# A change to a kernel

A Trainium2 kernel in raw Bass for eight cores. Each change is traced through the code before it is run; then its result is given, and at the end why.

## The reference

~~~python
import math
import jax, jax.numpy as jnp
from jax import lax
import numpy as np
D_MODEL = 1024
BATCH = 4
SEQ = 4096
DEPTH = 1
D_MIX = D_MODEL
W_A = D_MIX // 2
W_B = D_MIX - W_A
CHUNK = 128
HEADS_A = 8
DH_A = W_A // HEADS_A
SPATIAL_INIT_STD = 0.02
S5_GROUP = 16
S5_GROUPS = W_B // S5_GROUP
S5_STATE = 64
DT_MIN = 1e-3
DT_MAX = 1e-1
N_EXPERT_GROUPS = 4
EXPERTS_PER_GROUP = 8
TOP_K = 2
D_EXPERT = 256
PLE_DIM = 256
EPS = 1e-6
kernel_name = "hymba_gmlp_s5_hmoe_block"
def rmsnorm(x, g):
    xf = x.astype(jnp.float32)
    y = xf * lax.rsqrt(jnp.mean(xf * xf, axis=-1, keepdims=True) + EPS)
    return (y * g.astype(jnp.float32)).astype(x.dtype)
def gmlp_mixer(u, v, sgu_gain, w_s, b_s):
    bsz, seq, _ = u.shape
    u = jax.nn.gelu(u)
    v = rmsnorm(jax.nn.gelu(v), sgu_gain)
    v = v.reshape(bsz, seq // CHUNK, CHUNK, HEADS_A, DH_A)
    mask = jnp.tril(jnp.ones((CHUNK, CHUNK), dtype=v.dtype))
    z = jnp.einsum('hts,bcshd->bcthd', w_s * mask, v) + b_s.T[None, None, :, :, None]
    return u * z.reshape(bsz, seq, W_A)
def s5_mixer(s, a_re, a_im, log_dt, b_re, b_im, c_re, c_im, d_skip, w_glu, b_glu):
    dtype = s.dtype
    f32 = jnp.float32
    bsz, seq, _ = s.shape
    sf = s.astype(f32)
    lam = lax.complex(a_re.astype(f32), a_im.astype(f32))
    dt = jnp.exp(log_dt.astype(f32))[:, None]
    a_bar = jnp.exp(lam * dt)
    b_mat = lax.complex(b_re.astype(f32), b_im.astype(f32))
    b_bar = ((a_bar - 1.0) / lam)[..., None] * b_mat
    ug = sf.reshape(bsz, seq, S5_GROUPS, S5_GROUP).astype(jnp.complex64)
    bu = jnp.einsum('gpc,bsgc->bsgp', b_bar, ug)
    a_seq = jnp.broadcast_to(a_bar, bu.shape)
    def combine(left, right):
        a_l, b_l = left
        a_r, b_r = right
        return a_r * a_l, a_r * b_l + b_r
    _, states = lax.associative_scan(combine, (a_seq, bu), axis=1)
    c_mat = lax.complex(c_re.astype(f32), c_im.astype(f32))
    y = jnp.einsum('gcp,bsgp->bsgc', c_mat, states).real.reshape(bsz, seq, W_B)
    y = jax.nn.gelu(y + d_skip.astype(f32) * sf)
    gl = y @ w_glu.astype(f32) + b_glu.astype(f32)
    out = gl[..., :W_B] * jax.nn.sigmoid(gl[..., W_B:])
    return out.astype(dtype)
def hier_moe(xn, w_coarse, b_coarse, w_fine, b_fine, w_gate_e, w_up_e, w_down_e):
    bsz, seq, d = xn.shape
    n = bsz * seq
    xt = xn.reshape(n, d)
    xf = xt.astype(jnp.float32)
    pc = jax.nn.softmax(xf @ w_coarse.astype(jnp.float32) + b_coarse.astype(jnp.float32), axis=-1)
    g_sel = jnp.argmax(pc, axis=-1)
    p_g = jnp.max(pc, axis=-1)
    lf_all = jnp.einsum('nd,gde->nge', xf, w_fine.astype(jnp.float32)) + b_fine.astype(jnp.float32)
    lf = jnp.take_along_axis(lf_all, g_sel[:, None, None], axis=1)[:, 0]
    pf = jax.nn.softmax(lf, axis=-1)
    top_v, top_i = lax.top_k(pf, TOP_K)
    top_w = top_v / jnp.sum(top_v, axis=-1, keepdims=True) * p_g[:, None]
    comb_e = jnp.sum(jax.nn.one_hot(top_i, EXPERTS_PER_GROUP, dtype=jnp.float32) * top_w[..., None], axis=1)
    comb = (jax.nn.one_hot(g_sel, N_EXPERT_GROUPS, dtype=jnp.float32)[:, :, None] * comb_e[:, None, :]).astype(xt.dtype)
    y = jnp.zeros((n, d), dtype=xt.dtype)
    for g in range(N_EXPERT_GROUPS):
        h = jax.nn.silu(jnp.einsum('nd,edf->nef', xt, w_gate_e[g])) * jnp.einsum('nd,edf->nef', xt, w_up_e[g])
        y = y + jnp.einsum('nef,efd->nd', h * comb[:, g, :, None], w_down_e[g])
    return y.reshape(bsz, seq, d)
def setup_inputs(seed: int = 0) -> dict:
    key = jax.random.key(seed)
    ks = iter(jax.random.split(key, 40))
    L, D = DEPTH, D_MODEL
    G, P, C = S5_GROUPS, S5_STATE, S5_GROUP
    NG, EPG, F = N_EXPERT_GROUPS, EXPERTS_PER_GROUP, D_EXPERT
    nrm = lambda shape, std: jax.random.normal(next(ks), shape, jnp.float32) * std
    gain = lambda shape: 1.0 + nrm(shape, 0.02)
    n_idx = jnp.arange(P, dtype=jnp.float32)
    return {
        "x": nrm((BATCH, SEQ, D), 1.0),
        "p": nrm((L, BATCH, SEQ, PLE_DIM), 1.0),
        "norm1": gain((L, D)),
        "w_in": nrm((L, D, 2 * W_A + W_B), D ** -0.5),
        "sgu_norm": gain((L, W_A)),
        "w_spatial": nrm((L, HEADS_A, CHUNK, CHUNK), SPATIAL_INIT_STD),
        "b_spatial": gain((L, HEADS_A, CHUNK)),
        "a_re": -0.5 + nrm((L, G, P), 0.01),
        "a_im": math.pi * n_idx[None, None, :] + nrm((L, G, P), 0.01),
        "log_dt": jax.random.uniform(next(ks), (L, G), jnp.float32, math.log(DT_MIN), math.log(DT_MAX)),
        "b_re": nrm((L, G, P, C), (2 * C) ** -0.5),
        "b_im": nrm((L, G, P, C), (2 * C) ** -0.5),
        "c_re": nrm((L, G, C, P), (2 * P) ** -0.5),
        "c_im": nrm((L, G, C, P), (2 * P) ** -0.5),
        "d_skip": nrm((L, W_B), 1.0),
        "w_glu": nrm((L, W_B, 2 * W_B), W_B ** -0.5),
        "b_glu": nrm((L, 2 * W_B), 0.02),
        "out_norm_a": gain((L, W_A)),
        "out_norm_b": gain((L, W_B)),
        "w_out": nrm((L, D_MIX, D), D_MIX ** -0.5),
        "norm2": gain((L, D)),
        "w_coarse": nrm((L, D, NG), D ** -0.5),
        "b_coarse": nrm((L, NG), 0.01),
        "w_fine": nrm((L, NG, D, EPG), D ** -0.5),
        "b_fine": nrm((L, NG, EPG), 0.01),
        "w_gate_e": nrm((L, NG, EPG, D, F), D ** -0.5),
        "w_up_e": nrm((L, NG, EPG, D, F), D ** -0.5),
        "w_down_e": nrm((L, NG, EPG, F, D), F ** -0.5),
        "norm3": gain((L, D)),
        "w_ple_gate": nrm((L, D, D), D ** -0.5),
        "w_ple_proj": nrm((L, PLE_DIM, D), PLE_DIM ** -0.5),
        "final_norm": gain((D,)),
    }
def reference(x, p, norm1, w_in, sgu_norm, w_spatial, b_spatial, a_re, a_im, log_dt,
              b_re, b_im, c_re, c_im, d_skip, w_glu, b_glu, out_norm_a, out_norm_b,
              w_out, norm2, w_coarse, b_coarse, w_fine, b_fine, w_gate_e, w_up_e,
              w_down_e, norm3, w_ple_gate, w_ple_proj, final_norm):
    h = x
    for i in range(DEPTH):
        hn = rmsnorm(h, norm1[i])
        proj = hn @ w_in[i]
        u = proj[..., :W_A]
        v = proj[..., W_A:2 * W_A]
        s = proj[..., 2 * W_A:]
        o_a = gmlp_mixer(u, v, sgu_norm[i], w_spatial[i], b_spatial[i])
        o_b = s5_mixer(s, a_re[i], a_im[i], log_dt[i], b_re[i], b_im[i], c_re[i], c_im[i],
                       d_skip[i], w_glu[i], b_glu[i])
        mix = jnp.concatenate([rmsnorm(o_a, out_norm_a[i]), rmsnorm(o_b, out_norm_b[i])], axis=-1)
        h = h + mix @ w_out[i]
        h = h + hier_moe(rmsnorm(h, norm2[i]), w_coarse[i], b_coarse[i], w_fine[i], b_fine[i],
                         w_gate_e[i], w_up_e[i], w_down_e[i])
        gate = jax.nn.sigmoid(rmsnorm(h, norm3[i]) @ w_ple_gate[i])
        h = h + gate * (p[i] @ w_ple_proj[i])
    return rmsnorm(h, final_norm)
~~~

## The kernel

This version passes the check below. Parts that the changes do not touch are left out, as marked.

~~~python
import math
import numpy as np
import ml_dtypes
from contextlib import ExitStack
import concourse.bass as bass
import concourse.mybir as mybir
# ... lines 7 to 21 stand in the diff
def _is_psum_key(k):
    if isinstance(k, tuple):
        k = k[0]
    return isinstance(k, str) and k.startswith("ps")
class Op:
    __slots__ = ("eng", "fn", "deps", "signal", "seq", "is_dma", "slot", "target", "idx")
class V:
    def __init__(self, ap, keys):
        self.ap = ap
        self.keys = tuple(keys) if isinstance(keys, (list, tuple)) else (keys,)
    def __getitem__(self, idx):
        return V(self.ap[idx], self.keys)
    def rk(self, *keys):
        return V(self.ap, keys)
    def re(self, pattern, **kw):
        return V(self.ap.rearrange(pattern, **kw), self.keys)
    def bc(self, shape):
        return V(self.ap.broadcast_to(list(shape)), self.keys)
    def us(self, d):
        return V(self.ap.unsqueeze(d), self.keys)
class Prog:
    def __init__(self, nc):
        self.nc = nc
        self.ops = []
# ... lines 46 to 53 stand in the diff
    def tile(self, shape, dtype, key=None, es=None):
        self.uid += 1
        name = f"t{self.uid}"
        t = (es or self.es).enter_context(self.nc.sbuf_tensor(name, list(shape), dtype))
        return V(t[:], key or name)
    def ptile(self, shape, dtype, key=None, es=None):
        self.uid += 1
        name = f"p{self.uid}"
        t = (es or self.es).enter_context(self.nc.psum_tensor(name, list(shape), dtype))
        return V(t[:], key or name)
    def _s(self, k):
        s = self.st.get(k)
# ... lines 66 to 72 stand in the diff
        op.signal = False
        op.seq = 0
        op.is_dma = is_dma
        op.idx = len(self.ops)
        deps = set(extra_deps)
# ... lines 78 to 93 left out
        for k in pwrites:
            s = self._s(k)
            if s["r"]:
                s["war"] = list(s["r"]) + list(s["w"])
                s["r"] = []
                s["w"] = []
            deps.update(s["war"])
# ... lines 101 to 116 stand in the diff
        self.ops.append(op)
        return op
    def barrier(self):
        deps = set(self.last.values()) | set(self.dmas_since_barrier)
# ... lines 121 to 127 stand in the diff
        ops = self.ops
        def skip_same(dop, op):
            return dop.eng == op.eng and (not op.is_dma) and (dop.eng == "pe" or not SAME_ENG_WAIT)
        for op in ops:
            for d in op.deps:
# ... lines 133 to 136 left out
        cnt = {}
# ... lines 138 to 143 left out
        dsem = [self.es.enter_context(nc.semaphore(f"dsem{i}")) for i in range(N_DMA_SEMS)]
        streams = {e: [op for op in ops if op.eng == e] for e in engs}
        def run(eng_name, eng):
            waited = {}
            for op in streams[eng_name]:
                need = {}
                for d in op.deps:
                    dop = ops[d]
                    if dop.is_dma:
                        key = ("d", dop.slot)
                        val = dop.target
                    else:
                        if skip_same(dop, op):
                            continue
                        key = ("e", dop.eng)
                        val = dop.seq
                    if val > need.get(key, 0):
                        need[key] = val
                if op.is_dma:
                    key = ("d", op.slot)
                    val = op.target - 16
                    if val > need.get(key, 0):
                        need[key] = val
                for key, val in need.items():
                    if waited.get(key, 0) >= val:
                        continue
                    waited[key] = val
                    sem = dsem[key[1]] if key[0] == "d" else sems[key[1]]
                    eng.wait_ge(sem, val)
                if op.fn is None:
                    continue
                ins = op.fn(eng)
                if op.is_dma:
                    ins.then_inc(dsem[op.slot], 16)
                elif op.signal:
                    ins.then_inc(sems[op.eng], 1)
# ... lines 180 to 197 left out
        reads = []
# ... lines 199 to 203 left out
        return dict(reads=reads, writes=list(out.keys))
# ... lines 205 to 207 left out
    def tt(self, out, a, b, op, eng="dve", pw=False):
        self.add(eng, lambda e: e.tensor_tensor(out=out.ap, in0=a.ap, in1=b.ap, op=op), **self._rw(out, (a, b), pw))
    def ts(self, out, a, s1, op0, s2=None, op1=None, eng="dve", pw=False):
        kw = {}
        if op1 is not None:
            kw["op1"] = op1
        self.add(eng, lambda e: e.tensor_scalar(out=out.ap, in0=a.ap, scalar1=self._a(s1), scalar2=self._a(s2), op0=op0, **kw),
                 **self._rw(out, (a, s1, s2), pw))
    def stt(self, out, a, s, b, op0, op1, pw=False):
        self.add("dve", lambda e: e.scalar_tensor_tensor(out=out.ap, in0=a.ap, scalar=self._a(s), in1=b.ap, op0=op0, op1=op1),
                 **self._rw(out, (a, s, b), pw))
    def actf(self, out, a, func, scale=None, bias=None, accum=None, pw=False):
        kw = {}
        if scale is not None:
            kw["scale"] = self._a(scale)
        if bias is not None:
            kw["bias"] = self._a(bias)
        rw = self._rw(out, (a, scale, bias), pw)
        if accum is not None:
            kw["accum_out"] = accum.ap
            rw.setdefault("writes", [])
            rw["writes"] = list(rw["writes"]) + list(accum.keys)
        self.add("act", lambda e: e.activation(out=out.ap, in_=a.ap, func=func, **kw), **rw)
    def cp(self, out, a, eng="dve", pw=False):
        if eng == "act":
            self.add("act", lambda e: e.copy(out=out.ap, in_=a.ap), **self._rw(out, (a,), pw))
        else:
            self.add(eng, lambda e: e.tensor_copy(out=out.ap, in_=a.ap), **self._rw(out, (a,), pw))
    def mm(self, out, lhsT, rhs, start, stop):
        self.add("pe", lambda e: e.matmul(out.ap, lhsT=lhsT.ap, rhs=rhs.ap, start=start, stop=stop),
                 reads=list(lhsT.keys) + list(rhs.keys), pwrites=list(out.keys))
    def tr(self, out, a, ident):
        self.add("pe", lambda e: e.transpose(out=out.ap, in_=a.ap, identity=ident.ap),
                 reads=list(a.keys) + list(ident.keys), pwrites=list(out.keys))
    def scan(self, out, d0, d1, init):
        self.add("dve", lambda e: e.tensor_tensor_scan(out=out.ap, data0=d0.ap, data1=d1.ap, initial=self._a(init),
                                                        op0=ALU.mult, op1=ALU.add),
# ... lines 245 to 259 stand in the diff
        for s_ in reversed(range(ns)):
# ... lines 261 to 267 stand in the diff
        I[name] = nc.dram_tensor(name, list(shape), dt, kind="ExternalInput").ap()
    din("x", [NTOK, 1024]); din("xprev", [NTOK, 1024]); din("p", [NTOK, 256])
    din("w_in", [1024, 1536]); din("w_glu", [512, 1024]); din("w_out", [1024, 1024])
    din("w_pg", [1024, 1024]); din("w_pp", [256, 1024])
    din("wg", [32, 1024, 256]); din("wu", [32, 1024, 256]); din("wd", [32, 256, 1024])
    din("wr", [1024, 36]); din("br", [1, 36])
    din("gvec", [6, 1024])
    din("bsp", [128, 512]); din("wsT", [8, 128, 128]); din("maskS", [128, 128]); din("gT", [128, 8])
# ... lines 276 to 289 stand in the diff
    P.cp(identb, ident)
    gbc = P.tile([128, 1024], F32, "gbc")
    mixTb = P.tile([128, 4, NTOK], BF16, "mixTb")
    def load_gain(row, n=1024, col0=0):
        P.dma(gbc[:, 0:n], I["gvec"][row:row + 1, col0:col0 + n].partition_broadcast(128).rearrange("p a n -> p (a n)"))
# ... lines 295 to 298 left out
        P.tt(out, tmp, nhalf, ALU.pow, eng="pool")
    def norm_tm(src, dst_bf, scratch, ss, tmp, rstd, lo_bf=None, xf=None):
        P.actf(scratch, src, AF.Square, accum=ss)
# ... lines 302 to 308 left out
    es_p1 = ExitStack()
    es_a = ExitStack()
    sm = lambda shape, key=None, dt=F32: P.tile(shape, dt, key, es=es_a)
    NSEG = 64
    NCH = 128
    rho = P.tile([128, 16], F32, "rho", es=es_a)
    Rr = P.tile([128, 16, NSEG], F32, "Rr", es=es_a); Ri = P.tile([128, 16, NSEG], F32, "Ri", es=es_a)
    QTp = P.tile([128, 32, 2, 128], BF16, "QTp", es=es_a)
    MT = P.tile([128, 32, 128], BF16, "MT", es=es_a)
    PT = P.tile([128, 16, 2, 128], BF16, "PT", es=es_a)
# ... lines 319 to 330 left out
    ctmp = [sm([128, 2048]) for _ in range(4)]
# ... lines 332 to 341 left out
    def newt(shape=(128, 16)):
# ... lines 343 to 347 left out
        P.tt(orr, t1, t2, ALU.subtract, pw=True); P.tt(oi, t3, t4, ALU.add, pw=True)
# ... lines 349 to 364 left out
        m2_ = newt(); P.stt(m2_, bb, -float(bit), mneg, ALU.mult, ALU.add); mneg = m2_
# ... lines 366 to 378 left out
    cc = [1.0] + [(-1.0) ** k / math.factorial(2 * k) for k in range(1, 8)]
# ... lines 380 to 386 left out
    for _ in range(4):
# ... lines 388 to 406 left out
        sh = (128, 16, n)
# ... lines 408 to 417 left out
    m2 = newt(); P.tt(t1, A8r, A8r, ALU.mult); P.tt(t2, A8i, A8i, ALU.mult); P.tt(m2, t1, t2, ALU.add)
# ... lines 419 to 427 left out
        sh = (128, 16, n)
# ... lines 429 to 431 left out
    S4 = (128, 16, 8, 16)
# ... lines 433 to 447 left out
    with ExitStack() as es_sp:
# ... lines 449 to 458 left out
        for q2 in range(8):
            pt_ = ps_t[q2 % 2]
            for k_ in range(2):
                gp = q2 * 2 + k_
                for ri, pn in ((0, PNr), (1, PNi)):
# ... lines 464 to 488 stand in the diff
    P.dma(bglu_bc, I["bglu"].partition_broadcast(128).rearrange("p a n -> p (a n)"))
    dsk_bc = P.tile([128, 512], F32, "dsk_bc", es=es_a)
    P.dma(dsk_bc, I["gvec"][5:6, 512:1024].partition_broadcast(128).rearrange("p a n -> p (a n)"))
    gob_bc = P.tile([128, 512], F32, "gob_bc", es=es_a)
    P.dma(gob_bc, I["gvec"][4:5, 512:1024].partition_broadcast(128).rearrange("p a n -> p (a n)"))
# ... lines 494 to 508 left out
    xst = [P.tile([128, 1024], F32, f"xst{i}", es=es_a) for i in range(2)]
# ... lines 510 to 520 left out
    es_ps = ExitStack()
# ... lines 522 to 530 left out
    def A_front(blk):
        main = blk >= 2
        src = I["x"] if main else I["xprev"]
        t0 = (blk % 2) * 1024
        zb = Zb2[blk % 2]; ub = Ub2[blk % 2]
        for half in range(2):
            for tl in range(4):
# ... lines 538 to 543 stand in the diff
                P.actf(xnb[tl], xs_, AF.Copy, scale=srs[k])
            for rnd in range(2):
                for dq in range(4):
                    dc = rnd * 4 + dq
                    for tl in range(4):
                        P.tr(psN_q(dq)[:, tl * 128:(tl + 1) * 128], xnb[tl][:, dc * 128:(dc + 1) * 128], identb)
                for dq in range(4):
                    dc = rnd * 4 + dq
# ... lines 552 to 630 left out
        for ct in range(4):
# ... lines 632 to 652 left out
        for ct in range(4):
# ... lines 654 to 668 left out
    A_out(2, 0)
    A_level1(3, halves=(1,))
    A_out(2, 1)
    A_out(3, 0)
# ... lines 673 to 690 stand in the diff
    Winu = Winuv[:, :, 0:512].rk("Winu"); Winv = Winuv[:, :, 512:1024].rk("Winv")
    P.dma(Winu, I["w_in"][:, 0:512].rearrange("(c p) f -> p c f", p=128), q="pool")
    P.dma(Winv, I["w_in"][:, 512:1024].rearrange("(c p) f -> p c f", p=128), q="pool")
    Wout = P.tile([128, 8, 1024], BF16, "Wout", es=es_b)
# ... lines 695 to 717 left out
    es_ps = ExitStack()
# ... lines 719 to 732 left out
        for dc in range(8):
# ... lines 734 to 737 left out
        for dc in range(8):
            P.mm(psU[t % 2], xnTt[t % 2][:, dc, :], Winu[:, dc, :], dc == 0, dc == 7)
        for dc in range(8):
# ... lines 741 to 748 left out
        for hh in range(8):
# ... lines 750 to 757 left out
        for ct in range(4):
# ... lines 759 to 762 left out
    def b_s7(t):
        cols = slice(t * 128, (t + 1) * 128)
        for hh in range(2):
            o = psD[:, hh * 512:(hh + 1) * 512]
            for kk in range(8):
                lhs = mTa[t % 2][:, kk, :] if kk < 4 else mixTb[:, kk - 4, cols]
                P.mm(o, lhs, Wout[:, kk, hh * 512:(hh + 1) * 512], kk == 0, kk == 7)
        P.tt(h_tm[:, t, :].rk(("h", t)), xsb2[t % 2], psD, ALU.add)
    pipeline(16, [b_s0, b_s1, b_s1b, b_s2, b_s3, b_s4, b_s5, b_s6, b_s6b, b_s7])
    P.barrier()
# ... lines 773 to 804 stand in the diff
    wrh = P.tile([128, 8, 36], BF16, "wrh", es=es_n); wrl = P.tile([128, 8, 36], BF16, "wrl", es=es_n)
    P.cp(wrh, wrf); P.tt(wrl, wrf, wrh, ALU.subtract)
    def ringn(n, shape, dt, name):
# ... lines 808 to 814 stand in the diff
    psH = [P.ptile([128, 8, 128], BF16, f"psH{i}", es=es_ps) for i in range(2)]
    psLo = [P.ptile([128, 8, 128], BF16, f"psLo{i}", es=es_ps) for i in range(2)]
# ... lines 817 to 843 stand in the diff
    pipeline(16, [n_s0, n_s1, n_s2, n_s2b, n_s3])
# ... lines 845 to 949 stand in the diff
    sq3 = P.tile([128, 1024], BF16, "sq3", es=es_3)
    NS3 = 3
    ss3 = [ring3(NS3, [128, 1], F32, f"ss3{j}_") for j in range(2)]
    st3 = [ring3(NS3, [128, 1], F32, f"st3{j}_") for j in range(2)]
    sr3 = [ring3(NS3, [128, 1], F32, f"sr3{j}_") for j in range(2)]
    es_ps = ExitStack()
    psT3 = P.ptile([128, 8, 128], BF16, "psT3", es=es_ps)
    psP3 = P.ptile([128, 8, 128], BF16, "psP3", es=es_ps)
    psGt = [P.ptile([128, 1024], F32, f"psGt{i}", es=es_ps) for i in range(2)]
# ... lines 959 to 971 stand in the diff
            P.tr(psP3[:, kk, :], pbf[t % 2][:, kk * 128:(kk + 1) * 128], identb)
    def c_s1b(t):
        P.cp(x3T[t % 2], psT3, eng="dve")
        P.cp(pTt[t % 2], psP3[:, 0:2, :], eng="act")
    def c_s2(t):
        for hh in range(2):
            for dc in range(8):
                P.mm(psGt[t % 2][:, hh * 512:(hh + 1) * 512], x3T[t % 2][:, dc, :], Wpg[:, dc, hh * 512:(hh + 1) * 512], dc == 0, dc == 7)
        for hh in range(2):
            for kk in range(2):
                P.mm(psPp[:, hh * 512:(hh + 1) * 512], pTt[t % 2][:, kk, :], Wpp[:, kk, hh * 512:(hh + 1) * 512], kk == 0, kk == 1)
    def c_s3(t):
        P.actf(gts[t % 2], psGt[t % 2], AF.Sigmoid)
        P.tt(gts[t % 2], gts[t % 2], psPp, ALU.mult)
        P.tt(hk_(t), hk_(t), gts[t % 2], ALU.add)
    def c_s4(t):
        P.actf(sq3, hk_(t), AF.Square, accum=ss3[1][t % NS3])
        rstd_from_ss(ss3[1][t % NS3], 1024, st3[1][t % NS3], sr3[1][t % NS3])
# ... lines 990 to 996 stand in the diff
    P.emit(final_wait_keys=["OUT"])
    return nc
def _host_consts():
    c = {}
    c["ident"] = np.eye(128, dtype=np.float32)
    s = np.arange(128)
    c["maskS"] = (s[:, None] <= s[None, :]).astype(np.float32)
    i_of = s // 16
# ... lines 1005 to 1010 stand in the diff
def _pgc(a):
    return np.ascontiguousarray(a.reshape(16, 2, 64, 16).transpose(1, 2, 0, 3).reshape(128, 256))
def make_in_maps(inputs):
    f = lambda k: np.asarray(inputs[k], dtype=np.float32)
# ... lines 1015 to 1039 left out
    for c in range(8):
        b, half = c // 2, c % 2
        m = dict(shared)
        m["x"] = np.ascontiguousarray(x[b, half * NTOK:(half + 1) * NTOK])
        m["xprev"] = np.ascontiguousarray(x[b, 0:NTOK]) if half == 1 else np.zeros((NTOK, 1024), np.float32)
# ... lines 1045 to 1053 stand in the diff
def kernel(**inputs):
    results = run(inputs)
    out = np.zeros((4, 4096, 1024), np.float32)
    for c in range(8):
        b, half = c // 2, c % 2
        out[b, half * NTOK:(half + 1) * NTOK] = results[c]["out"]
    return out
~~~

## The check

Each version is built for the chip and then run in the instruction-level simulator with its race detector on. The run must end, and the outputs must be finite and agree with the reference within bounds. A version can fail by a data race, a semaphore race, a deadlock, NaN or inf, wrong values, a read of memory that it has not written, or a refusal by the build. The simulator fills memory that was never written with NaN and refuses most reads of bytes that still belong to an earlier tile.

## Change 1, to the kernel above

~~~diff
--- before.py
+++ after.py
@@ -7,15 +7,16 @@
 from concourse.bass_utils import run_bass_kernel_spmd
 F32 = mybir.dt.float32
 BF16 = mybir.dt.bfloat16
+I32 = mybir.dt.int32
 AF = mybir.ActivationFunctionType
 ALU = mybir.AluOpType
 SAME_ENG_WAIT = True
-N_DMA_SEMS = 24
-DEBUG = {}
-STOP_AFTER = None
-SUB = None
+N_DMA_SEMS = 44
+DMA_CLS = {"hw": (0, 12), "sw": (12, 12), "cast": (24, 8), "wld": (32, 4), "gat": (36, 4), "yst": (40, 4)}
 NO_HALO = False
-N_EXPERTS_RUN = 32
+NE = 32
+NCHUNK = 63
+WSZ = 128 * 6144
 EPS = 1e-6
 NTOK = 2048
 GELU = AF.Gelu_apprx_tanh
@@ -46,8 +47,8 @@
         self.es = ExitStack()
         self.st = {}
         self.dma_uses = [0] * N_DMA_SEMS
-        self.n_dma = 0
-        self.n_dma_sw = 0
+        self.cls_n = {}
+        self.keep = set()
         self.uid = 0
         self.last = {}
         self.dmas_since_barrier = []
@@ -66,7 +67,7 @@
         if s is None:
             s = self.st[k] = {"w": [], "r": [], "war": []}
         return s
-    def add(self, eng, fn, reads=(), writes=(), pwrites=(), is_dma=False, extra_deps=()):
+    def add(self, eng, fn, reads=(), writes=(), pwrites=(), is_dma=False, extra_deps=(), cls=None):
         op = Op()
         op.eng = eng
         op.fn = fn
@@ -101,16 +102,15 @@
             s["w"].append(op.idx)
         deps.discard(op.idx)
         if is_dma:
-            half = N_DMA_SEMS // 2
-            if eng == "pool":
-                op.slot = half + self.n_dma_sw % half
-                self.n_dma_sw += 1
-            else:
-                op.slot = self.n_dma % half
-                self.n_dma += 1
+            cls = cls or ("sw" if eng == "pool" else "hw")
+            base, cnt = DMA_CLS[cls]
+            k = self.cls_n.get(cls, 0)
+            self.cls_n[cls] = k + 1
+            op.slot = base + k % cnt
             self.dma_uses[op.slot] += 1
             op.target = 16 * self.dma_uses[op.slot]
-            self.dmas_since_barrier.append(op.idx)
+            if cls != "cast":
+                self.dmas_since_barrier.append(op.idx)
         elif fn is not None:
             self.last[eng] = op.idx
         op.deps = deps
@@ -121,7 +121,7 @@
         self.dmas_since_barrier = []
         for e in ("pe", "act", "dve", "pool", "sp"):
             self.add(e, None, extra_deps=deps)
-        self.st = {}
+        self.st = {k: v for k, v in self.st.items() if k in self.keep}
     def emit(self, final_wait_keys=()):
         nc = self.nc
         self.add("sp", None, reads=final_wait_keys)
@@ -245,15 +245,28 @@
                  **self._rw(out, (d0, d1, init), True))
     def recip(self, out, a):
         self.add("dve", lambda e: e.reciprocal(out=out.ap, in_=a.ap), **self._rw(out, (a,), False))
-    def dma(self, out, a, q="sp", pw=False, **kw):
+    def dma(self, out, a, q="sp", pw=False, cls=None, **kw):
         oap = self._a(out)
         iap = self._a(a)
-        reads = list(a.keys) if isinstance(a, V) else []
+        rd = list(a.keys) if isinstance(a, V) else []
         wk = list(out.keys) if isinstance(out, V) else ["OUT"]
-        if pw or not isinstance(out, V):
-            self.add(q, lambda e: e.dma_start(out=oap, in_=iap, **kw), reads=reads, pwrites=wk, is_dma=True)
-        else:
-            self.add(q, lambda e: e.dma_start(out=oap, in_=iap, **kw), reads=reads, writes=wk, is_dma=True)
+        which = dict(pwrites=wk) if (pw or not isinstance(out, V)) else dict(writes=wk)
+        self.add(q, lambda e: e.dma_start(out=oap, in_=iap, **kw), reads=rd, is_dma=True, cls=cls, **which)
+    def gather(self, out, table, idx, cls="gat"):
+        self.add("pool", lambda e: e.indirect_dma_start(out=out.ap, out_offset=None, in_=table.ap,
+                                                        in_offset=bass.IndirectOffsetOnAxis(ap=idx.ap, axis=0)),
+                 reads=list(table.keys) + list(idx.keys), writes=list(out.keys), is_dma=True, cls=cls)
+    def dma_at(self, out, table, sel, size, most, q="sp", cls="wld"):
+        self.uid += 1
+        rname = f"sel{self.uid}"
+        def fn(e):
+            with e.register(rname) as r:
+                e.reg_load(r, sel.ap)
+                v = bass.RuntimeValue.of_register_unchecked(r, min_val=0, max_val=most)
+                ins = e.dma_start(out=out.ap, in_=table.ap[bass.ds(v, size)].rearrange("(p n) -> p n", p=128))
+                e.free_register(e.get_value_cache().lookup(v * 2).val)
+            return ins
+        self.add(q, fn, reads=list(table.keys) + list(sel.keys), writes=list(out.keys), is_dma=True, cls=cls)
 def pipeline(nt, stages):
     ns = len(stages)
     for step in range(nt + ns - 1):
@@ -261,7 +274,7 @@
             t = step - s_
             if 0 <= t < nt:
                 stages[s_](t)
-def build_program(nc, dbg_specs):
+def build_program(nc):
     P = Prog(nc)
     I = {}
     def din(name, shape, dt=F32):
@@ -276,14 +289,23 @@
     din("are", [128, 16]); din("aim", [128, 16]); din("ldt", [128, 16])
     din("bre", [128, 256]); din("bim", [128, 256]); din("cre", [128, 256]); din("cim", [128, 256])
     din("maskM", [128, 128]); din("hmask", [128, 2])
-    din("bglu", [1, 1024]); din("ident", [128, 128])
+    din("bglu", [1, 1024]); din("ident", [128, 128]); din("cst", [128, 384])
     out_d = nc.dram_tensor("out", [NTOK, 1024], F32, kind="ExternalOutput").ap()
-    D = {}
-    for name, shape in dbg_specs.items():
-        D[name] = nc.dram_tensor(name, list(shape), F32, kind="ExternalOutput").ap()
-    def dump(name, v, shape2d=None):
-        if name in D:
-            P.dma(D[name], v)
+    wbf_t = nc.dram_tensor("wbf", [NE * WSZ], BF16, kind="Internal").ap()
+    xnd = V(nc.dram_tensor("xnd", [NTOK, 1024], BF16, kind="Internal").ap(), "xnd")
+    yd_t = nc.dram_tensor("yd", [NCHUNK * 128, 1024], F32, kind="Internal").ap()
+    wkeys = [("wbf", e) for e in range(NE)]
+    P.keep = set(wkeys)
+    casts = []
+    for e in range(NE):
+        casts.append((e, 0, 2048, 8, I["wg"][e].rearrange("(c p) f -> p c f", p=128)))
+        casts.append((e, 2048, 4096, 8, I["wu"][e].rearrange("(c p) f -> p c f", p=128)))
+        casts.append((e, 4096, 6144, 2, I["wd"][e].rearrange("(c p) f -> p c f", p=128)))
+    def cast_next(n):
+        for _ in range(n):
+            if casts:
+                e, c0, c1, cc, src = casts.pop(0)
+                P.dma(V(wbf_t[e * WSZ:(e + 1) * WSZ].rearrange("(p n) -> p n", p=128)[:, c0:c1].rearrange("p (c f) -> p c f", c=cc), ("wbf", e)), src, q="pool", pw=True, cls="cast")
     ident = P.tile([128, 128], F32, "ident")
     identb = P.tile([128, 128], BF16, "identb")
     P.dma(ident, I["ident"])
@@ -464,25 +486,8 @@
                     P.tr(pt_[:, 2 * k_ + ri, :], pn[:, gp].re("p i c -> p (i c)"), ident)
             P.cp(PT[:, q2 * 2:(q2 + 1) * 2].re("p a b c -> p (a b) c"), pt_, eng="act", pw=True)
         P.barrier()
-    def dump_bf(name, v2d, ncols):
-        if name not in D:
-            return
-        for i, c0 in enumerate(range(0, ncols, 2048)):
-            n_ = min(2048, ncols - c0)
-            tmp = ctmp[i % 4][:, 0:n_]
-            P.cp(tmp, v2d[:, c0:c0 + n_])
-            P.dma(D[name][:, c0:c0 + n_], tmp)
-    dump_bf("MT", MT.re("p g c -> p (g c)"), 32 * 128)
-    dump_bf("PT", PT.re("p a b c -> p (a b c)"), 16 * 2 * 128)
-    dump_bf("QT", QTp.re("p a b c -> p (a b c)"), 32 * 2 * 128)
-    if "Rr" in D:
-        P.dma(D["Rr"], Rr.re("p a b -> p (a b)")); P.dma(D["Ri"], Ri.re("p a b -> p (a b)")); P.dma(D["rho"], rho)
     P.barrier()
     es_s.close()
-    if STOP_AFTER == "setup":
-        es_a.close(); es_p1.close()
-        P.emit(final_wait_keys=["OUT"])
-        return nc
     Wglu = P.tile([128, 4, 1024], BF16, "Wglu", es=es_a)
     P.dma(Wglu, I["w_glu"].rearrange("(c p) f -> p c f", p=128), q="pool")
     bglu_bc = P.tile([128, 1024], F32, "bglu_bc", es=es_a)
@@ -538,6 +543,7 @@
                 tt_i = half * 4 + tl
                 xs_ = xst[tt_i % 2]
                 P.dma(xs_, src[t0 + tt_i * 128: t0 + (tt_i + 1) * 128, :])
+                cast_next(3)
                 k = tt_i % 2
                 P.actf(sq_scr, xs_, AF.Square, accum=sst[k])
                 rstd_from_ss(sst[k], 1024, stmp[k], srs[k])
@@ -673,18 +679,7 @@
     A_out(3, 1)
     P.barrier()
     es_ps.close()
-    if "mixTb" in D:
-        mf = xst[0]
-        for ct in range(4):
-            for hh in range(2):
-                P.cp(mf, mixTb[:, ct, hh * 1024:(hh + 1) * 1024])
-                P.dma(D["mixTb"][:, ct * NTOK + hh * 1024: ct * NTOK + (hh + 1) * 1024], mf)
-        P.barrier()
     es_a.close()
-    if STOP_AFTER == "A":
-        es_p1.close()
-        P.emit(final_wait_keys=["OUT"])
-        return nc
     h_tm = P.tile([128, 16, 1024], F32, "h")
     es_b = ExitStack()
     Winuv = P.tile([128, 8, 1024], BF16, "Winuv", es=es_b)
@@ -773,32 +768,21 @@
     es_ps.close()
     es_b.close()
     es_p1.close()
-    if "h1" in D:
-        P.dma(D["h1"].rearrange("(t p) d -> p t d", p=128), h_tm)
-        P.barrier()
-    if STOP_AFTER == "B":
-        P.emit(final_wait_keys=["OUT"])
-        return nc
-    xnT = P.tile([128, 8, NTOK], BF16, "xnT")
     Wpg = P.tile([128, 8, 1024], BF16, "Wpg")
     Wpp = P.tile([128, 2, 1024], BF16, "Wpp")
+    yidx = P.tile([128, 2, 16], I32, "yidx")
+    wts = P.tile([128, 2, 16], F32, "wts")
     es_m = ExitStack()
     load_gain(1)
     br_bc = P.tile([128, 36], F32, "br_bc", es=es_m)
     P.dma(br_bc, I["br"].partition_broadcast(128).rearrange("p a n -> p (a n)"))
+    cst = P.tile([128, 384], F32, "cst", es=es_m)
+    P.dma(cst, I["cst"])
+    P.dma(Wpg, I["w_pg"].rearrange("(c p) f -> p c f", p=128), q="pool")
+    P.dma(Wpp, I["w_pp"].rearrange("(c p) f -> p c f", p=128), q="pool")
     logit = P.tile([128, 16, 36], F32, "logit", es=es_m)
-    comb = P.tile([128, 16, 4, 8], F32, "comb", es=es_m)
-    NB = 3
-    Wg = [P.tile([128, 8, 256], BF16, f"Wg{i}", es=es_m) for i in range(NB)]
-    Wu = [P.tile([128, 8, 256], BF16, f"Wu{i}", es=es_m) for i in range(NB)]
-    Wd = [P.tile([128, 2, 1024], BF16, f"Wd{i}", es=es_m) for i in range(NB)]
-    def load_expert(e):
-        b = e % NB
-        P.dma(Wg[b], I["wg"][e].rearrange("(c p) f -> p c f", p=128), q="pool")
-        P.dma(Wu[b], I["wu"][e].rearrange("(c p) f -> p c f", p=128), q="pool")
-        P.dma(Wd[b], I["wd"][e].rearrange("(c p) f -> p c f", p=128), q="pool")
-    for e in range(min(NB - 1, N_EXPERTS_RUN)):
-        load_expert(e)
+    eid = P.tile([1, 64], I32, "eid", es=es_m)
+    idx = P.tile([128, 64], I32, "idx", es=es_m)
     es_n = ExitStack()
     wrf = P.tile([128, 8, 36], F32, "wrf", es=es_n)
     P.dma(wrf, I["wr"].rearrange("(c p) f -> p c f", p=128))
@@ -808,7 +792,8 @@
         return [P.tile(shape, dt, f"{name}{i}", es=es_n) for i in range(n)]
     xfs = ringn(3, [128, 1024], F32, "xf")
     sq2 = P.tile([128, 1024], BF16, "sq2", es=es_n)
-    xhi = ringn(2, [128, 1024], BF16, "xhi"); xlo = ringn(2, [128, 1024], BF16, "xlo")
+    xhi = ringn(3, [128, 1024], BF16, "xhi"); xlo = ringn(2, [128, 1024], BF16, "xlo")
+    hiTt = ringn(2, [128, 8, 128], BF16, "hiTt")
     loTt = ringn(2, [128, 8, 128], BF16, "loTt")
     ss2 = ringn(3, [128, 1], F32, "ss2_"); st2 = ringn(3, [128, 1], F32, "st2_"); sr2 = ringn(3, [128, 1], F32, "sr2_")
     es_ps = ExitStack()
@@ -817,27 +802,26 @@
     psLG = [P.ptile([128, 512], F32, f"psLG{i}", es=es_ps) for i in range(2)]
     def hk2(t):
         return h_tm[:, t, :].rk(("h", t))
-    def xk2(t):
-        return xnT[:, :, t * 128:(t + 1) * 128].rk(("xnT2", t // 4))
     def n_s0(t):
         P.actf(sq2, hk2(t), AF.Square, accum=ss2[t % 3])
         rstd_from_ss(ss2[t % 3], 1024, st2[t % 3], sr2[t % 3])
     def n_s1(t):
         P.stt(xfs[t % 3], hk2(t), sr2[t % 3], gbc, ALU.mult, ALU.mult)
-        P.cp(xhi[t % 2], xfs[t % 3], eng="act")
-        P.tt(xlo[t % 2], xfs[t % 3], xhi[t % 2], ALU.subtract)
+        P.cp(xhi[t % 3], xfs[t % 3], eng="act")
+        P.dma(V(xnd.ap[t * 128:(t + 1) * 128, :], "xnd"), xhi[t % 3], pw=True)
+        P.tt(xlo[t % 2], xfs[t % 3], xhi[t % 3], ALU.subtract)
     def n_s2(t):
         for dc in range(8):
-            P.tr(psH[t % 2][:, dc, :], xhi[t % 2][:, dc * 128:(dc + 1) * 128], identb)
+            P.tr(psH[t % 2][:, dc, :], xhi[t % 3][:, dc * 128:(dc + 1) * 128], identb)
         for dc in range(8):
             P.tr(psLo[t % 2][:, dc, :], xlo[t % 2][:, dc * 128:(dc + 1) * 128], identb)
     def n_s2b(t):
-        P.add("act", lambda e, t=t: e.copy(out=xk2(t).ap, in_=psH[t % 2].ap), reads=list(psH[t % 2].keys), pwrites=list(xk2(t).keys))
+        P.cp(hiTt[t % 2], psH[t % 2], eng="act")
         P.cp(loTt[t % 2], psLo[t % 2], eng="dve")
     def n_s3(t):
         terms = []
         for dc in range(8):
-            terms += [(xk2(t)[:, dc, :], wrh[:, dc, :]), (xk2(t)[:, dc, :], wrl[:, dc, :]), (loTt[t % 2][:, dc, :], wrh[:, dc, :])]
+            terms += [(hiTt[t % 2][:, dc, :], wrh[:, dc, :]), (hiTt[t % 2][:, dc, :], wrl[:, dc, :]), (loTt[t % 2][:, dc, :], wrh[:, dc, :])]
         for n_, (l_, r_) in enumerate(terms):
             P.mm(psLG[t % 2][:, 0:36], l_, r_, n_ == 0, n_ == len(terms) - 1)
         P.tt(logit[:, t, :], psLG[t % 2][:, 0:36], br_bc, ALU.add, pw=True)
@@ -845,105 +829,156 @@
     P.barrier()
     es_ps.close()
     es_n.close()
-    rt = lambda shape, key=None: P.tile(shape, F32, key, es=es_m)
+    es_r = ExitStack()
+    rt = lambda shape, dt=F32: P.tile(shape, dt, None, es=es_r)
     AXX = mybir.AxisListType.X
     def reduce_x(out, in_, op):
         P.add("dve", lambda e: e.tensor_reduce(out=out.ap, in_=in_.ap, axis=AXX, op=op),
               reads=list(in_.keys), writes=list(out.keys))
+    d4 = cst[:, 0:4]; d8 = cst[:, 4:12]; tcol = cst[:, 12:28]; pcol = cst[:, 28:29]
+    io64 = cst[:, 32:96]; io128 = cst[:, 96:224]; lneg_f = cst[:, 224:352]
+    lneg = rt([128, 128], BF16); P.cp(lneg, lneg_f, eng="act")
+    onesb = rt([128, 128], BF16)
+    P.add("pool", lambda e: e.memset(onesb.ap, 1.0), writes=list(onesb.keys))
+    ones32 = rt([128, 32])
+    P.add("pool", lambda e: e.memset(ones32.ap, 1.0), writes=list(ones32.keys))
+    S4 = (128, 16, 4); S8 = (128, 16, 8)
+    def onehot_max(src, desc, shape, mx):
+        reduce_x(mx, src, ALU.max)
+        ge = rt(list(shape)); P.tt(ge, src, mx.us(2).bc(shape), ALU.is_ge)
+        P.tt(ge, ge, desc.us(1).bc(shape), ALU.mult)
+        mk = rt([128, 16]); reduce_x(mk, ge, ALU.max)
+        oh = rt(list(shape)); P.tt(oh, desc.us(1).bc(shape), mk.us(2).bc(shape), ALU.is_equal)
+        return oh
     lc = logit[:, :, 0:4]
-    mxc = rt([128, 16]); reduce_x(mxc, lc, ALU.max)
-    ec = rt([128, 16, 4]); P.tt(ec, lc, mxc.us(2).bc((128, 16, 4)), ALU.subtract)
-    ohg = rt([128, 16, 4]); P.ts(ohg, ec, 1e30, ALU.mult, s2=1.0, op1=ALU.add)
-    P.ts(ohg, ohg, 0.0, ALU.max, s2=1.0, op1=ALU.min)
+    mxc = rt([128, 16])
+    ohg = onehot_max(lc, d4, S4, mxc)
+    ec = rt([128, 16, 4]); P.tt(ec, lc, mxc.us(2).bc(S4), ALU.subtract)
     P.actf(ec, ec, AF.Exp)
     sec = rt([128, 16]); reduce_x(sec, ec, ALU.add)
     pg = rt([128, 16]); P.recip(pg, sec)
-    lfa = logit[:, :, 4:36].re("p t (g e) -> p t g e", g=4)
-    msk = rt([128, 16, 4, 8]); P.tt(msk, lfa, ohg.us(3).bc((128, 16, 4, 8)), ALU.mult)
-    lf = rt([128, 16, 8])
-    P.tt(lf, msk[:, :, 0, :], msk[:, :, 1, :], ALU.add)
-    P.tt(lf, lf, msk[:, :, 2, :], ALU.add); P.tt(lf, lf, msk[:, :, 3, :], ALU.add)
-    top8 = rt([128, 16, 8])
-    for t in range(16):
-        P.add("dve", lambda e, t=t: e.max(out=top8.ap[:, t, :], in_=lf.ap[:, t, :]),
-              reads=list(lf.keys), pwrites=list(top8.keys))
-    m1 = top8[:, :, 0:1]; m2_ = top8[:, :, 1:2]
-    ef = rt([128, 16, 8]); P.tt(ef, lf, m1.bc((128, 16, 8)), ALU.subtract)
-    P.actf(ef, ef, AF.Exp)
-    mk2 = rt([128, 16, 8]); P.tt(mk2, lf, m2_.bc((128, 16, 8)), ALU.subtract)
-    P.ts(mk2, mk2, 1e30, ALU.mult, s2=1.0, op1=ALU.add)
-    P.ts(mk2, mk2, 0.0, ALU.max, s2=1.0, op1=ALU.min)
-    P.tt(ef, ef, mk2, ALU.mult)
-    den2 = rt([128, 16]); reduce_x(den2, ef, ALU.add)
-    rd2 = rt([128, 16]); P.recip(rd2, den2)
-    P.tt(rd2, rd2, pg, ALU.mult)
-    P.tt(ef, ef, rd2.us(2).bc((128, 16, 8)), ALU.mult)
-    P.tt(comb, ohg.us(3).bc((128, 16, 4, 8)), ef.us(2).bc((128, 16, 4, 8)), ALU.mult)
-    if "comb" in D:
-        P.dma(D["comb"].rearrange("(t p) e -> p t e", p=128), comb.re("p t g e -> p t (g e)"))
-    he = [P.tile([128, 2, 512], BF16, f"he{i}", es=es_m) for i in range(2)]
-    gsb = [P.tile([128, 512], BF16, f"gsb{i}", es=es_m) for i in range(2)]
+    SGE = (128, 16, 4, 8)
+    msk = rt(list(SGE)); P.tt(msk, logit[:, :, 4:36].re("p t (g e) -> p t g e", g=4), ohg.us(3).bc(SGE), ALU.mult)
+    lf = rt(list(S8)); reduce_x(lf, msk.re("p t g e -> p t e g"), ALU.add)
+    m1 = rt([128, 16]); m2 = rt([128, 16])
+    oh1 = onehot_max(lf, d8, S8, m1)
+    lf2 = rt(list(S8)); P.stt(lf2, oh1, -1e30, lf, ALU.mult, ALU.add)
+    oh2 = onehot_max(lf2, d8, S8, m2)
+    q = rt([128, 16]); P.tt(q, m2, m1, ALU.subtract)
+    P.actf(q, q, AF.Exp)
+    M1 = rt(list(SGE)); P.tt(M1, ohg.us(3).bc(SGE), oh1.us(2).bc(SGE), ALU.mult)
+    M2 = rt(list(SGE)); P.tt(M2, ohg.us(3).bc(SGE), oh2.us(2).bc(SGE), ALU.mult)
+    Mb = rt([128, 16, 32], BF16); P.tt(Mb.re("p t (g e) -> p t g e", g=4), M1, M2, ALU.add)
+    cum = rt([128, 16, 32], BF16)
+    P.cp(cum[:, 0, :], Mb[:, 0, :], pw=True)
+    for t in range(1, 16):
+        P.tt(cum[:, t, :], cum[:, t - 1, :], Mb[:, t, :], ALU.add, pw=False)
+    w1d = rt([128, 16]); P.ts(w1d, q, 1.0, ALU.add)
+    P.recip(w1d, w1d)
+    P.tt(wts[:, 0, :], w1d, pg, ALU.mult, pw=True)
+    P.tt(wts[:, 1, :], wts[:, 0, :], q, ALU.mult, pw=True)
     es_ps = ExitStack()
-    psG = [P.ptile([128, 512], F32, f"psG{i}", es=es_ps) for i in range(2)]
-    psUu = [P.ptile([128, 512], F32, f"psUu{i}", es=es_ps) for i in range(2)]
-    psDn = [P.ptile([128, 1024], F32, f"psDn{i}", es=es_ps) for i in range(2)]
-    dn_cnt = [0]
-    def down_tile(e, tb, tl):
-        b = e % NB
-        hb = he[tb % 2]
-        tt_i = tb * 4 + tl
-        pd = psDn[dn_cnt[0] % 2]; dn_cnt[0] += 1
+    psRank = P.ptile([128, 512], F32, "psRank", es=es_ps)
+    psNe = P.ptile([128, 512], F32, "psNe", es=es_ps)
+    psIdx = P.ptile([128, 512], F32, "psIdx", es=es_ps)
+    psEid = P.ptile([128, 512], F32, "psEid", es=es_ps)
+    P.mm(psNe[:, 0:32], onesb, cum[:, 15, :], True, True)
+    P.mm(psRank, lneg, Mb.re("p t e -> p (t e)"), True, False)
+    P.mm(psRank, onesb, cum.re("p t e -> p (t e)"), False, True)
+    MAGIC2 = 12582912.0
+    HB = 63.5 / 128
+    na = rt([128, 32]); P.ts(na, psNe[:, 0:32], 1.0 / 128, ALU.mult, s2=HB, op1=ALU.add)
+    nb = rt([128, 32]); P.ts(nb, na, MAGIC2, ALU.add)
+    nch = rt([128, 32]); P.ts(nch, nb, -MAGIC2, ALU.add)
+    cend = rt([128, 32]); P.scan(cend, ones32, nch, 0.0)
+    cb = rt([128, 32]); P.tt(cb, cend, nch, ALU.subtract)
+    sb_ = rt([128, 32]); P.ts(sb_, cb, 128.0, ALU.mult)
+    eqc = rt([128, 32]); P.ts(eqc, cend, pcol, ALU.is_le)
+    ecol = rt([128, 1]); reduce_x(ecol, eqc, ALU.add)
+    ecolb = rt([128, 1], BF16); P.ts(ecolb, ecol, float(NE - 1), ALU.min)
+    P.mm(psEid[0:1, 0:128], ecolb, identb, True, True)
+    P.ts(eid, psEid[0:1, 0:64], float(WSZ), ALU.mult)
+    slots = rt([128, 16, 32]); P.tt(slots, psRank.re("p (t e) -> p t e", t=16), sb_.us(1).bc((128, 16, 32)), ALU.add)
+    slot = rt([128, 2, 16])
+    for k, Mk in enumerate((M1, M2)):
+        Mf = Mk.re("p t g e -> p t (g e)")
+        P.tt(Mf, Mf, slots, ALU.mult)
+        red = rt([128, 16]); reduce_x(red, Mf, ALU.add)
+        P.cp(slot[:, k, :], red, pw=True)
+    P.cp(yidx, slot)
+    ha = rt([128, 32]); P.ts(ha, slot.re("p k t -> p (k t)"), 1.0 / 128, ALU.mult, s2=-HB, op1=ALU.add)
+    hb = rt([128, 32]); P.ts(hb, ha, MAGIC2, ALU.add)
+    hi_ = rt([128, 32]); P.ts(hi_, hb, -MAGIC2, ALU.add)
+    lo_ = rt([128, 32]); P.stt(lo_, hi_, -128.0, slot.re("p k t -> p (k t)"), ALU.mult, ALU.add)
+    OHlo = rt([128, 32, 128], BF16)
+    OHhi = rt([128, 32, 64], BF16)
+    RH = rt([128, 32, 128], BF16)
+    for qd in range(4):
+        js = slice(qd * 8, (qd + 1) * 8)
+        sh = (128, 8, 64)
+        P.tt(OHhi[:, js, :].rk(("OHhi", qd)), hi_[:, js].us(2).bc(sh), io64.us(1).bc(sh), ALU.is_equal)
+        P.ts(RH[:, js, 0:64].rk(("RH", qd)), OHhi[:, js, :].rk(("OHhi", qd)), pcol, ALU.mult, pw=True)
+        tv = tcol[:, (qd % 2) * 8:(qd % 2) * 8 + 8]
+        P.tt(RH[:, js, 64:128].rk(("RH", qd)), OHhi[:, js, :].rk(("OHhi", qd)), tv.us(2).bc(sh), ALU.mult, pw=True)
+        sh = (128, 8, 128)
+        P.tt(OHlo[:, js, :].rk(("OHlo", qd)), lo_[:, js].us(2).bc(sh), io128.us(1).bc(sh), ALU.is_equal)
+        for j in range(qd * 8, qd * 8 + 8):
+            P.mm(psIdx[:, 0:128], OHlo[:, j, :].rk(("OHlo", qd)), RH[:, j, :].rk(("RH", qd)), j == 0, j == 31)
+    tid = rt([128, 64]); P.cp(tid, psIdx[:, 0:64])
+    P.stt(idx, psIdx[:, 64:128], 128.0, tid, ALU.mult, ALU.add)
+    P.barrier()
+    es_ps.close()
+    es_r.close()
+    NB = 6
+    Wx = [P.tile([128, 6144], BF16, f"Wx{i}", es=es_m) for i in range(NB)]
+    xg = [P.tile([128, 1024], BF16, f"xg{i}", es=es_m) for i in range(4)]
+    xgT = [P.tile([128, 8, 128], BF16, f"xgT{i}", es=es_m) for i in range(2)]
+    gsb = [P.tile([128, 256], BF16, f"gsb{i}", es=es_m) for i in range(2)]
+    he = [P.tile([128, 256], BF16, f"he{i}", es=es_m) for i in range(2)]
+    heT = [P.tile([128, 2, 128], BF16, f"heT{i}", es=es_m) for i in range(2)]
+    ysb = [P.tile([128, 1024], F32, f"ysb{i}", es=es_m) for i in range(2)]
+    es_ps = ExitStack()
+    psXg = [P.ptile([128, 8, 128], BF16, f"psXg{i}", es=es_ps) for i in range(2)]
+    psGU = [P.ptile([128, 512], F32, f"psGU{i}", es=es_ps) for i in range(2)]
+    psHT = [P.ptile([128, 8, 128], BF16, f"psHT{i}", es=es_ps) for i in range(2)]
+    psY = [P.ptile([128, 512], F32, f"psY{i}", es=es_ps) for i in range(2)]
+    wbf = V(wbf_t, wkeys)
+    def m_w(i):
+        P.dma_at(Wx[i % NB], wbf, eid[:, i:i + 1], WSZ, (NE - 1) * WSZ)
+        P.gather(xg[i % 4], xnd, idx[:, i:i + 1])
+    def m_t(i):
+        for dc in range(8):
+            P.tr(psXg[i % 2][:, dc, :], xg[i % 4][:, dc * 128:(dc + 1) * 128], identb)
+        P.cp(xgT[i % 2], psXg[i % 2])
+    def m_u(i):
+        w = Wx[i % NB]
+        for dc in range(8):
+            rhs = w[:, 0:4096].re("p (a c f) -> p a c f", a=2, c=8)[:, :, dc, :]
+            P.mm(psGU[i % 2].re("p (a f) -> p a f", a=2), xgT[i % 2][:, dc, :], rhs, dc == 0, dc == 7)
+        P.actf(gsb[i % 2], psGU[i % 2][:, 0:256], AF.Silu)
+        P.tt(he[i % 2], gsb[i % 2], psGU[i % 2][:, 256:512], ALU.mult)
+    def m_h(i):
+        for ft in range(2):
+            P.tr(psHT[i % 2][:, ft, :], he[i % 2][:, ft * 128:(ft + 1) * 128], identb)
+        P.cp(heT[i % 2], psHT[i % 2][:, 0:2, :], eng="act")
+    def m_d(i):
+        w = Wx[i % NB][:, 4096:6144].re("p (c f) -> p c f", c=2)
         for hh in range(2):
             for ft in range(2):
-                P.mm(pd[:, hh * 512:(hh + 1) * 512], hb[:, ft, tl * 128:(tl + 1) * 128],
-                     Wd[b][:, ft, hh * 512:(hh + 1) * 512], ft == 0, ft == 1)
-        hk = h_tm[:, tt_i, :].rk(("h", tt_i))
-        P.stt(hk, pd, comb[:, tt_i, e // 8, (e % 8):(e % 8) + 1], hk, ALU.mult, ALU.add)
-    for e in range(N_EXPERTS_RUN):
-        b = e % NB
-        for tb in range(4):
-            if tb == 1 and e + NB - 1 < N_EXPERTS_RUN:
-                load_expert(e + NB - 1)
-            if tb == 2 and e == min(4, N_EXPERTS_RUN - 1):
-                P.dma(Wpg, I["w_pg"].rearrange("(c p) f -> p c f", p=128), q="pool")
-                P.dma(Wpp, I["w_pp"].rearrange("(c p) f -> p c f", p=128), q="pool")
-            xk = xnT[:, :, tb * 512:(tb + 1) * 512].rk(("xnT2", tb))
-            if tb >= 1:
-                pend = [(e, tb - 1, tl) for tl in range(4)]
-            elif e >= 1:
-                pend = [(e - 1, 3, tl) for tl in range(4)]
-            else:
-                pend = []
-            for ft in range(2):
-                pg_ = psG[ft]; pu_ = psUu[ft]
-                for dc in range(8):
-                    P.mm(pg_, Wg[b][:, dc, ft * 128:(ft + 1) * 128], xk[:, dc, :], dc == 0, dc == 7)
-                if pend:
-                    down_tile(*pend.pop(0))
-                for dc in range(8):
-                    P.mm(pu_, Wu[b][:, dc, ft * 128:(ft + 1) * 128], xk[:, dc, :], dc == 0, dc == 7)
-                P.actf(gsb[ft], pg_, AF.Silu)
-                P.tt(he[tb % 2][:, ft, :], gsb[ft], pu_, ALU.mult, pw=True)
-                if pend:
-                    down_tile(*pend.pop(0))
-    for tl in range(4):
-        down_tile(N_EXPERTS_RUN - 1, 3, tl)
+                P.mm(psY[hh], heT[i % 2][:, ft, :], w[:, ft, hh * 512:(hh + 1) * 512], ft == 0, ft == 1)
+            P.cp(ysb[i % 2][:, hh * 512:(hh + 1) * 512], psY[hh], eng=("dve" if hh == 0 else "act"), pw=True)
+        P.dma(V(yd_t[i * 128:(i + 1) * 128, :], "yd"), ysb[i % 2], pw=True, cls="yst")
+    pipeline(NCHUNK, [m_w, lambda i: None, m_t, m_u, m_h, m_d])
     P.barrier()
     es_ps.close()
     es_m.close()
-    if "h2" in D:
-        P.dma(D["h2"].rearrange("(t p) d -> p t d", p=128), h_tm)
-        P.barrier()
-    if STOP_AFTER == "moe":
-        P.emit(final_wait_keys=["OUT"])
-        return nc
     es_3 = ExitStack()
     load_gain(2)
     gbc2 = P.tile([128, 1024], F32, "gbc2", es=es_3)
     P.dma(gbc2, I["gvec"][3:4, :].partition_broadcast(128).rearrange("p a n -> p (a n)"))
     def ring3(n, shape, dt, name):
         return [P.tile(shape, dt, f"{name}{i}", es=es_3) for i in range(n)]
-    pst = ring3(2, [128, 256], F32, "ptst"); pbf = ring3(2, [128, 256], BF16, "pbf")
+    pst = ring3(3, [128, 256], F32, "ptst"); pbf = ring3(2, [128, 256], BF16, "pbf")
     xh3 = ring3(2, [128, 1024], BF16, "xh3"); x3T = ring3(2, [128, 8, 128], BF16, "x3T")
     pTt = ring3(2, [128, 2, 128], BF16, "pTt")
     gts = ring3(2, [128, 1024], F32, "gts"); ost = ring3(2, [128, 1024], F32, "ost")
@@ -959,13 +994,20 @@
     psPp = P.ptile([128, 1024], F32, "psPp", es=es_ps)
     def hk_(t):
         return h_tm[:, t, :].rk(("h", t))
+    ygs = [ring3(2, [128, 1024], F32, f"yg{k}_") for k in range(2)]
+    yd = V(yd_t, "yd")
+    def c_sg(t):
+        P.dma(pst[t % 3], I["p"][t * 128:(t + 1) * 128, :])
+        for k in range(2):
+            P.gather(ygs[k][t % 2], yd, yidx[:, k, t:t + 1])
     def c_s0(t):
-        P.dma(pst[t % 2], I["p"][t * 128:(t + 1) * 128, :])
+        for k in range(2):
+            P.stt(hk_(t), ygs[k][t % 2], wts[:, k, t:t + 1], hk_(t), ALU.mult, ALU.add)
         P.actf(sq3, hk_(t), AF.Square, accum=ss3[0][t % NS3])
         rstd_from_ss(ss3[0][t % NS3], 1024, st3[0][t % NS3], sr3[0][t % NS3])
     def c_s1(t):
         P.stt(xh3[t % 2], hk_(t), sr3[0][t % NS3], gbc, ALU.mult, ALU.mult)
-        P.cp(pbf[t % 2], pst[t % 2], eng="act")
+        P.cp(pbf[t % 2], pst[t % 3], eng="act")
         for dc in range(8):
             P.tr(psT3[:, dc, :], xh3[t % 2][:, dc * 128:(dc + 1) * 128], identb)
         for kk in range(2):
@@ -990,7 +1032,7 @@
     def c_s5(t):
         P.stt(ost[t % 2], hk_(t), sr3[1][t % NS3], gbc2, ALU.mult, ALU.mult)
         P.dma(out_d[t * 128:(t + 1) * 128, :], ost[t % 2])
-    pipeline(16, [c_s0, c_s1, c_s1b, c_s2, c_s3, c_s4, c_s5])
+    pipeline(16, [c_sg, c_s0, c_s1, c_s1b, c_s2, c_s3, c_s4, c_s5])
     P.barrier()
     es_ps.close()
     es_3.close()
@@ -1005,6 +1047,11 @@
     c["maskM"] = (i_of[None, :] >= i_of[:, None]).astype(np.float32)
     hm = np.zeros((128, 2), np.float32); hm[:64, 0] = 1; hm[64:, 1] = 1
     c["hmask"] = hm
+    cst = np.zeros((128, 384), np.float32)
+    cst[:, 0:4] = np.arange(4, 0, -1); cst[:, 4:12] = np.arange(8, 0, -1); cst[:, 12:28] = np.arange(16)
+    cst[:, 28] = s; cst[:, 32:96] = np.arange(64); cst[:, 96:224] = np.arange(128)
+    cst[:, 224:352] = np.where(s[:, None] >= s[None, :], -1.0, 0.0)
+    c["cst"] = cst
     return c
 def _pg(a):
     return np.ascontiguousarray(a.reshape(16, 2, 64).transpose(1, 2, 0).reshape(128, 16))
@@ -1045,9 +1092,9 @@
         m["p"] = np.ascontiguousarray(p[b, half * NTOK:(half + 1) * NTOK])
         in_maps.append(m)
     return in_maps
-def run(inputs, dbg_specs=None, cores=8):
+def run(inputs, cores=8):
     nc = bass.Bass("TRN2", target_bir_lowering=False)
-    build_program(nc, dbg_specs or {})
+    build_program(nc)
     in_maps = make_in_maps(inputs)[:cores]
     res = run_bass_kernel_spmd(nc, in_maps, core_ids=list(range(cores)))
     return res.results
~~~

### Trace

1. Hunks in the diff's order.
- Constants: `N_DMA_SEMS = 44`, six slot classes in `DMA_CLS`, `NE`, `NCHUNK = 63`, `WSZ`.
- `Prog`: `cls_n` and `keep`; `add` gains `cls`; slots come per class; `if cls != "cast"` guards `dmas_since_barrier`; `barrier` keeps the state of keys in `keep`.
- `dma` gains `cls`; new `gather` and `dma_at`.
- `build_program`: debug dumps go; DRAM buffers `wbf`, `xnd`, `yd`; list `casts`; `cast_next(3)` in `A_front`.
- After phase B: `xnT` goes; `yidx`, `wts`, `cst`, `eid`, `idx` come; `Wpg` and `Wpp` load earlier.
- Norm phase: `xhi` ring of 3, `hiTt`, store to `xnd`.
- Router: one-hots, ranks, chunk table, index table; PSUM `psRank`, `psNe`, `psIdx`, `psEid`.
- Expert loop over 63 chunks, rings `Wx` 6, `xg` 4, the rest 2.
- Final phase: stage `c_sg`, rings `ygs`, `pst` of 3.
- Host: `cst` constants; `run` loses its debug argument.

2. Slot classes. The ranges are 0-11, 12-23, 24-31, 32-35, 36-39, 40-43: disjoint, 44 in all. Each DMA first waits for `op.target - 16` on its slot, so one slot never has two in flight, and no wait can be met by another DMA's partial counts. That closes the semaphore-sharing question.

3. Cast count. `casts` has 32 × 3 = 96 entries. `A_front` runs 2 halves × 4 tiles × 3 = 24 per block; four blocks give 96. The calls of `A_front` are left out; `main = blk >= 2` and `blk % 2` point to blocks 0-3.

4. What orders the casts before the weight loads? They are outside the barrier, by `if cls != "cast"`, so the key state must do it: `P.keep = set(wkeys)` with `wkeys = [("wbf", e) ...]`, and the reader is `wbf = V(wbf_t, wkeys)`. The writer is `P.dma(V(wbf_t[...]..., ("wbf", e)), src, q="pool", pw=True, cls="cast")`.
`V.__init__` says `self.keys = tuple(keys) if isinstance(keys, (list, tuple)) else (keys,)`. A bare tuple `("wbf", 5)` is therefore split into two keys: the string `"wbf"` and the integer 5. `rk(("h", t))` escapes this because `*keys` wraps the tuple once more; this call has no such wrapper.
So writers register under `"wbf"` and `e`; the reader asks for `("wbf", 0)` to `("wbf", 31)`. The names never meet, and neither writer key is in `keep`, so the next barrier drops them.

5. Does another wait cover them? Cast n uses slot 24 + n % 8, and before issue the pool waits for cast n - 8 on that slot. Cast 8 waits for cast 0; cast 95 waits for cast 87. So casts 0-87 are known complete on pool, and later pool operations carry that through a barrier by `self.last`. Casts 88-95 have no successor in their class. They are `wu` and `wd` of expert 29 and all of experts 30 and 31. No `wait_ge` in the printed stream logic names their final targets: barriers skip them, and `emit` waits only on `OUT`.

6. Could later pool DMAs stand in? `Winu`, `Wpg` and others are issued from pool afterwards and waited on. The Trainium skill's DMA page says two DMAs through one engine are not ordered and makes the completion semaphore the author's ordering. It also says a semaphore increment lands after earlier writes of that SDMA engine, and that SWDGE posts on all 16, so on silicon the bytes have very likely landed. That is an indirect effect of other semaphores; a detector that follows waits need not credit it. The suspicion stays open against the kernel.

7. Are the conflicting bytes read? `dma_at` on SP reads `WSZ` elements at `eid`, the expert of each chunk. With 4096 assignments over 32 experts, experts 29-31 practically always own chunks; spare chunks also take expert 31 by `float(NE - 1), ALU.min`. So the same DRAM bytes are written from pool and read from SP.

8. Chunk arithmetic. The sum of ceil(n/128) is at most 32 + 31 = 63 = `NCHUNK`. `n/128 + 63.5/128` rounded: n = 0 gives 0.496 to 0, n = 1 gives 0.504 to 1, 128 gives 1, 129 gives 2. Floor for `hi_`: slot 127 gives 0.496 to 0, slot 128 gives 0.504 to 1. Exact.

9. Ranks. `lneg` is -1 where s >= t, so its matmul subtracts this token and later ones in the tile; `onesb` times `cum` adds the inclusive total. The result is the exclusive rank. `cum` is at most 16 per entry, exact in bf16.

10. `eid`. The largest is 31 × 786432 = 93 × 2^18, exact in fp32 although above 2^24. `ds(v, size)` then ends at 32 × `WSZ`, in bounds.

11. Index table. `j = k*16 + t`, `tcol` picked by `(qd % 2) * 8`; `idx` = 128·t + p; padding slots give 0, a valid row. Each `yd` row of 63 × 128 is stored, so no gather meets an unwritten one.

12. `xnd` and `yd` use plain string keys, and their stores are classes `hw` and `yst`, which do enter `dmas_since_barrier`; the barriers before the expert loop and the final phase wait for them. These close.

13. Expert rings. Step s issues `m_d(s-5)` first and `m_w(s)` last; `Wx[s%6]` was last read by `m_d(s-6)` one step before, and the write carries that dependency. First trip: step 0 loads chunk 0. Middle: step 30 stores chunk 25, loads 30. Last: step 67 runs `m_d(62)`. Dependencies point backwards only, so no cycle.

14. PSUM. The expert loop has four pairs of one bank, 8; the final phase has 1 + 1 + 4 + 2 = 8. `psGU` takes 512 columns, one bank.

15. SBUF in bytes at the expert loop: `h` 65536, `mixTb` 16384, `gbc` 4096, identities 768, `Wpg` 16384, `Wpp` 4096, `yidx` and `wts` 256: 107520. `es_m` early: 144 + 1536 + 2304 + 256 + 256 = 4496. Loop tiles: 73728 + 8192 + 4096 + 1024 × 3 + 8192 = 97280. Total 209296 against about 212,800; about 3,500 left for small unseen persistent tiles. Tight, but fits by the printed lines.

16. Operand rules: each new VectorE instruction has at most one PSUM input; gathers run on pool from DRAM; `eid` is in SBUF. `reg_load` and the register freeing are builder behaviour that the page leaves unsettled.

17. Weighing. Arithmetic and the other buffers hold. The one fault is the split key of step 4: casts 88-95 have no direct wait ordering them before the SP weight loads. Values would probably be right in time order, so the forecast is a reported DRAM data race; the doubt is whether the detector credits later pool-queue DMAs.

Verdict before the run: it fails with a data race (chance of passing: 30 in 100).

### Result

The version passed the check. It also gave the right result on a Trainium2 chip.

## Why change 1 passed

A near version gave wrong values:

~~~text
output 0 (4, 4096, 1024): relative error 2.295e-01 (under 2e-2 is asked for); farthest at (2, 3825, 105): -1.790251612663269 for 0.4083012640476227
~~~

From that version to this one (the hunks that bear on the fault; 2 others are left out):

~~~diff
--- before.py
+++ after.py
@@ -930,5 +930,5 @@
     es_ps.close()
     es_r.close()
-    NB = 4
+    NB = 6
     Wx = [P.tile([128, 6144], BF16, f"Wx{i}", es=es_m) for i in range(NB)]
     xg = [P.tile([128, 1024], BF16, f"xg{i}", es=es_m) for i in range(4)]
@@ -967,7 +967,7 @@
             for ft in range(2):
                 P.mm(psY[hh], heT[i % 2][:, ft, :], w[:, ft, hh * 512:(hh + 1) * 512], ft == 0, ft == 1)
-            P.cp(ysb[i % 3][:, hh * 512:(hh + 1) * 512], psY[hh], eng=("dve" if hh == 0 else "act"), pw=True)
-        P.dma(V(yd_t[i * 128:(i + 1) * 128, :], "yd"), ysb[i % 3], pw=True, cls="yst")
-    pipeline(NCHUNK, [m_w, lambda i: None, lambda i: None, m_t, m_u, m_h, m_d])
+            P.cp(ysb[i % 2][:, hh * 512:(hh + 1) * 512], psY[hh], eng=("dve" if hh == 0 else "act"), pw=True)
+        P.dma(V(yd_t[i * 128:(i + 1) * 128, :], "yd"), ysb[i % 2], pw=True, cls="yst")
+    pipeline(NCHUNK, [m_w, lambda i: None, m_t, m_u, m_h, m_d])
     P.barrier()
     es_ps.close()
~~~

The easiest place to break is the weight ring against pipeline depth. `pipeline` runs later stages first, so in step s `m_w(s)` is issued last and refills `Wx[s % NB]`. The last reader, `m_d`, must be issued before that refill. Here `m_d(s-5)` runs in step s; with `NB = 6` the slot's last reader, `m_d(s-6)`, was issued in step s-1, and the refill carries that read as a dependency. `NB = 6` with the six-entry list `[m_w, lambda i: None, m_t, m_u, m_h, m_d]` keeps this right.

The near version had `NB = 4` and seven entries. `m_w(4)` refills slot 0 in step 4, after `m_u(0)` in that step, but `m_d(0)` comes in step 6. Gate and up use chunk 0's weights; down uses chunk 4's, usually another expert's. Dependencies follow program order, so the read waits for the wrong load and nothing races. Chunks 59 to 62 escape, having no later refill. Finite values with relative error 2.295e-01 fit this. The rule comes from the code.

The trace in hindsight. Step 13 closed the real risk with correct counts. The verdict failed in steps 6 and 17: "a detector that follows waits need not credit it" was taken as ground for a report.

Step 4 is right that `("wbf", e)` splits, so the key dependency is missing and `P.keep` never matches. Step 5 is right that casts 88 to 95 have no direct wait. But step 6 had the closing facts: the Trainium skill's DMA page says SWDGE posts from all 16 engines, and each increment lands only after that engine's earlier writes, across queues. `Winu`, `Winv`, `Wpg` and `Wpp` go out later on pool, enter `dmas_since_barrier`, and barriers wait for them before the expert loop. By that account the casts have landed; the same page still tells authors to wait on the DMA's own semaphore. Why the simulator raised nothing is not shown.

To carry over. When a change loads a ring of buffers in one pipeline stage and reads it in a later one, check that the slot's last reader is issued before its refill: compare ring depth with the distance between stages and the order inside a step. Before forecasting a race over a missing DMA wait, check which later waits already imply completion.
